# A change to a kernel

A Trainium2 kernel in raw Bass. Each change is traced through the code before it is run; then its result is given, and at the end why.

## The inputs

From the reference program:

~~~python
D_MODEL = 1024
BATCH = 1
SEQ = 256
DEPTH = 2
N_A = DEPTH // 2
N_B = DEPTH - N_A
HEAD_DIM = 64
MIX_WIDTH = D_MODEL
MEM_HEADS = 4
MEM_WIDTH = MEM_HEADS * HEAD_DIM
MEM_LEN = 256
CONV_CH = MIX_WIDTH - MEM_WIDTH
CONV_K = 3
NSA_HEADS = CONV_CH // HEAD_DIM
NSA_KV_GROUPS = 2
NSA_HPG = NSA_HEADS // NSA_KV_GROUPS
N_BRANCH = 3
NSA_Q_WIDTH = NSA_HEADS * HEAD_DIM
NSA_GATE_WIDTH = NSA_HEADS * N_BRANCH
CMP_LEN = 32
CMP_STRIDE = 16
CMP_HIDDEN = 256
SEL_BLOCK = 64
SEL_TOPK = 16
N_LOCAL_SEL = 2
WINDOW = 512
Q_BLOCK = 128
REL_BUCKETS = 32
REL_MAX_DIST = 1024
FF_DIM = 4 * D_MODEL
EPS = 1e-6
NEG = -1e30
FORCE_SCORE = 1e4
DEPTH_2 = 1
CHUNK = 64
NORM_EPS = 1e-6
RWKV_HEAD = 64
RWKV_WIDTH = D_MODEL
RWKV_HEADS = RWKV_WIDTH // RWKV_HEAD
DECAY_LORA = 64
AAA_LORA = 64
GATE_LORA = 128
RWKV_GN_EPS = 64e-5
RWKV_SPLITS = (RWKV_WIDTH, 2 * RWKV_WIDTH, 3 * RWKV_WIDTH, 3 * RWKV_WIDTH + DECAY_LORA, 3 * RWKV_WIDTH + DECAY_LORA + AAA_LORA)
SSD_WIDTH = 2 * D_MODEL
def setup_inputs(seed=0):
    out = dict(first_inputs(seed))
    for name, value in second_inputs(seed + 1).items():
        if name != "x":
            out[name + "_2"] = value
    return out
def setup_inputs(seed=0):
    import zlib
    import numpy as np
    out = dict(_drawn_inputs(seed))
    spreads = {}
    factors = {'b_q_gain': 5.214,
     'k_gain': 3.906,
     'mem_norm': 4.303,
     'mem_q_gain': 8.0,
     'mem_k_gain': 4.683,
     'b_gate_2': 3.558,
     'rwkv_w_decay_2': 4.713,
     'rwkv_k_k_2': 8.729,
     'rwkv_ln_g_2': 5.847,
     'rwkv_ln_b_2': 8.0,
     'ssd_norm_g_2': 3.428,
     'b_router_group_2': 38.469,
     'b_router_expert_2': 42.945,
     'cmp_pos': 2.811,
     'rwkv_r_k_2': 4.353,
     'ffn_norm_g_2': 4.361}
    for name, (base, spread) in spreads.items():
        noise = np.random.default_rng([zlib.crc32(name.encode()), seed]).standard_normal(out[name].shape)
        drawn = base * np.exp(spread * noise) if base else spread * noise
        out[name] = jnp.asarray(drawn.astype(out[name].dtype))
    for name, factor in factors.items():
        out[name] = (out[name] * factor).astype(out[name].dtype)
    return out
~~~

## The kernel

This version passes the check below. Parts that the changes do not touch are left out, as marked.

~~~python
from contextlib import ExitStack, contextmanager
import numpy as np
import concourse.bass as bass
from concourse import mybir
F32 = mybir.dt.float32
F32R = mybir.dt.float32r
BF16 = mybir.dt.bfloat16
I32 = mybir.dt.int32
ALU = mybir.AluOpType
ACT = mybir.ActivationFunctionType
AX = mybir.AxisListType
P = 128
S = 256
NT = S // P
D = 1024
KD = D // P
# ... lines 17 to 35 left out
CT = 64
CH = S // CT
R_COLS = 3 * RW + 2 * LORA + P
SW = 2048
SH = SW // HD
SG = 4
# ... lines 42 to 55 left out
def constants():
# ... lines 57 to 59 left out
    parts["minus_half"] = np.full((P, 32), -0.5)
# ... lines 61 to 95 left out
def three(pe, dst, left, right, start, stop):
    inside = not (start or stop)
    pe.matmul(dst, left[0], right[0], start=start, stop=False, skip_group_check=inside)
    pe.matmul(dst, left[0], right[1], start=False, stop=False, skip_group_check=inside)
    return pe.matmul(dst, left[1], right[0], start=False, stop=stop, skip_group_check=inside)
class Turning:
    def __init__(self, x, bank, ident, part, gain, turned, led, left):
        self.x, self.bank, self.ident, self.part, self.gain = x, bank, ident, part, gain
# ... lines 104 to 134 left out
        _, kc, cols = self.src[n]
# ... lines 136 to 141 left out
        before = [u for u in range(n - RING, -1, -RING) if self.src[u] is not None][:1]
        assert not before or before[0] < end
        if before and before[0] in self.done:
# ... lines 145 to 152 left out
def program(nc, a, out, at, dumps=()):
    with ExitStack() as ctx:
# ... lines 155 to 161 left out
        def sem(name):
            used.append(nc.alloc_semaphore(name=f"{name}_{len(seen)}_{len(used)}"))
# ... lines 164 to 177 left out
        ps = ctx.enter_context(nc.psum_tensor("ps", [P, 8, 512], F32))
# ... lines 179 to 246 left out
        def keep_warm(pe, n, bank=7):
# ... lines 248 to 250 left out
        def stage(name, n_jobs, produce, consume, on_vector=lambda j: j % 2 == 0, uses=(), loads=(), ahead=0):
            full, free_v, free_a = sem(name + "_full"), sem(name + "_free_v"), sem(name + "_free_a")
# ... lines 253 to 257 left out
            with meeting() as block:
                @block.tensor
                def _(pe):
                    for j in range(n_jobs):
# ... lines 262 to 264 left out
                        produce(pe, j, bank(j)).then_inc(full, 1)
                    for u, j in dict(uses).items():
                        stream.done[u] = (full, j + 1)
                @block.vector
                def _(dve):
                    chain = Chain(dve, chain_v)
                    for j in range(n_jobs):
                        if on_vector(j):
                            dve.wait_ge(full, j + 1)
                            consume(dve, j, bank(j), chain, True).then_inc(free_v, 1)
                @block.scalar
                def _(act):
                    chain = Chain(act, chain_a)
                    for j in range(n_jobs):
                        if not on_vector(j):
                            act.wait_ge(full, j + 1)
# ... lines 281 to 289 left out
        def split_stage(name, units, consume, src, pair=None, depth=3, on_vector=lambda j: j % 2 == 0, loads=(),
                        act_then=None, dve_then=None, on_pool=None, early=None, ahead=0, warm_after=0, turning=None):
            full, used, free_v, free_a = (sem(f"{name}_{s}") for s in ("full", "used", "free_v", "free_a"))
            w_hi, w_lo, h_hi, h_lo = (sem(f"{name}_{s}") for s in ("w_hi", "w_lo", "h_hi", "h_lo"))
# ... lines 294 to 301 left out
            whole = [], []
            n_full = n_used = 0
            for _, _, products in units:
                n_used += 1
                whole[1].append((used, n_used))
                done = [p[0] for p in products if p[6]]
                whole[0].append(done)
                n_full += len(done)
                n_used += not done
                whole[1].append((full, n_full) if done else (used, n_used))
            with ExitStack() as on:
# ... lines 313 to 317 left out
                def piece(n):
                    u = units[n // 2][0]
                    raw = stream.view(u)[:, (n % 2) * half_chunks:(n % 2 + 1) * half_chunks, :]
                    cols = stream.src[u][2]
                    return raw, [p[:, n % depth, 0:half_chunks * cols].rearrange("p (k c) -> p k c", c=cols)
                                 for p in w_split]
# ... lines 324 to 327 left out
                def programme(split_w, split_h, empty, later=None, split_next=None, turn=None):
                    for n in range(min(depth, n_pieces)):
                        for s in steps(n):
                            if own and n < len(groups):
                                split_h(n, s)
                            split_w(n, s)
# ... lines 334 to 336 left out
                    for n in range(len(units)):
                        for p in (2 * n + depth, 2 * n + 1 + depth):
                            if p < n_pieces:
                                split_w(p, slice(0, half_chunks))
# ... lines 341 to 344 left out
                        for j in whole[0][n]:
                            empty(j)
                        if later:
                            for j in whole[0][n - 1] if n else ():
                                later(j)
                    if later:
                        for j in whole[0][-1]:
                            later(j)
                with meeting() as block:
# ... lines 354 to 358 left out
                    def _(pe):
                        keep_warm(pe, 8)
                        for n, (u, first_chunk, products) in enumerate(units):
                            for half in range(2):
                                _, w = piece(2 * n + half)
                                for step, (job, kind, c0, width, t, first, last) in \
                                        [(s, p) for s in steps(2 * n + half) for p in products]:
                                    if job == products[0][0]:
                                        pe.wait_ge(w_lo, after(2 * n + half, step))
                                        if own:
                                            g = groups.index(first_chunk + half * half_chunks)
                                            pe.wait_ge(h_lo, after(g, step))
# ... lines 371 to 373 left out
                                    for k in range(step.start, step.stop):
# ... lines 375 to 378 left out
                                        if kind == "feature":
                                            mm = three(pe, bank(job)[:, 0:S], wk, [p[:, c, :] for p in pair],
                                                       start=begin, stop=end)
                                        else:
                                            mm = three(pe, bank(job)[:, 0:width],
                                                       [p[:, c, t * P:(t + 1) * P] for p in pair], wk,
                                                       start=begin, stop=end)
                                    if last and half == 1:
                                        mm.then_inc(full, 1)
# ... lines 388 to 396 left out
                    def _(act):
                        chain = Chain(act, chain_a)
                        def split_w(n, s):
                            u = units[n // 2][0]
                            act.wait_ge(stream.sems[u % RING], stream.need[u])
                            if n >= depth:
                                act.wait_ge(*whole[1][n - depth])
                            raw, w = piece(n)
                            act.activation(w[0][:, s, :], raw[:, s, :], ACT.Copy).then_inc(w_hi, 1)
# ... lines 406 to 408 left out
                        def empty(j):
                            if not on_vector(j):
                                act.wait_ge(full, j + 1)
# ... lines 412 to 420 left out
                        programme(split_w, split_h, empty, split_next=split_next,
                                  turn=turning and (lambda: turning.scalar(act)))
                    @block.vector
                    def _(dve):
                        chain = Chain(dve, chain_v)
                        def split_w(n, s):
                            dve.wait_ge(w_hi, after(n, s))
                            raw, w = piece(n)
                            dve.tensor_tensor(w[1][:, s, :], raw[:, s, :], w[0][:, s, :].bitcast(F32), ALU.subtract)\
                                .then_inc(w_lo, 1)
                        def split_h(g, s):
                            dve.wait_ge(h_hi, after(g, s))
                            c = slice(groups[g] + s.start, groups[g] + s.stop)
                            dve.tensor_tensor(pair[1][:, c, :], src[:, c, :], pair[0][:, c, :].bitcast(F32),
                                              ALU.subtract).then_inc(h_lo, 1)
                        def empty(j):
                            if on_vector(j):
                                dve.wait_ge(full, j + 1)
# ... lines 439 to 447 left out
                        programme(split_w, split_h, empty, later if dve_then else None, split_next,
                                  turning and (lambda: turning.vector(dve)))
                    @block.sync
                    def _(sp):
                        for dst, source in loads:
                            sp.dma_start(dst, source).then_inc(loaded, 16)
                        for n, (u, _, _) in enumerate(units):
                            stream.done[u] = (w_lo, 2 * (n + 1) + 2)
# ... lines 456 to 510 left out
        for name, _, n in gain_rows:
# ... lines 512 to 526 left out
        rows_landed = ctx.enter_context(nc.semaphore("rows_landed"))
        def opening(mem, rows, table, hb, kn, kv, sq, st):
            squared, diag, stat = sb("open_squared", [P, NT, D], on=opened), \
                sb("open_diag", [P, 2, NT, P], on=opened), sb("open_stat", [P, 2, 2, NT], on=opened)
# ... lines 531 to 537 left out
            full, kv_v, kv_a, k_squares, k_sums, k_added, k_roots, k_scaled, k_made, k_turned = \
                (sem("open_" + s) for s in ("full", "kv_v", "kv_a", "k_squares", "k_sums", "k_added", "k_roots",
# ... lines 540 to 545 left out
            with meeting() as block:
# ... lines 547 to 568 left out
                def _(sp):
# ... lines 570 to 572 left out
                    for l in range(2):
                        stream.done[u0 + l] = (full, NT * (l + 1))
# ... lines 575 to 591 left out
                def _(act):
# ... lines 593 to 607 left out
                    for l in range(2):
                        act.wait_ge(full, NT * l + 2)
# ... lines 610 to 620 left out
                def _(dve):
# ... lines 622 to 644 left out
                    def take_kv(l):
                        dve.wait_ge(full, NT * l + 1)
# ... lines 647 to 683 left out
                def _(pe):
                    def turn_rows(i, bank, c0):
                        pe.transpose(ps[:, bank, c0:c0 + P], rows[:, i, :], ident).then_inc(rows_turned, 1)
                    def project_memory(j):
# ... lines 688 to 690 left out
                        token_tile(pe, u0 + l, 0, 2 * MW, t, ps[:, j]).then_inc(full, 1)
# ... lines 692 to 1094 left out
        def mlp(layer, h_near, h_far, w_first):
# ... lines 1096 to 1104 left out
            ups, rest, rect, squared, hid_hi, hid_lo, downs, closed, w_hi, w_lo = \
                (sem(f"mlp{layer}_{s}") for s in ("ups", "rest", "summed", "squared", "hid_hi", "hid_lo", "downs",
                                                  "closed", "w_hi", "w_lo"))
            nm = UC // P
            nb = nm // 2
            with ExitStack() as on:
# ... lines 1111 to 1131 left out
                with meeting() as block:
                    @block.tensor
                    def _(pe):
                        def unit_products(i, b, first=False):
                            w = [[piece_slot(p, b * pieces + half) for p in w_split] for half in range(2)]
                            pe.wait_ge(w_lo, i * (body * pieces) + (b * pieces + 2))
                            for m0 in range(0, nm, 2):
                                for m, k in [(m0 + m, 4 * half + k) for half in range(2) for m in range(2)
                                             for k in range(4)]:
                                    if first and k == 4 and m == 0:
                                        pe.wait_ge(turning.left, KD // 2)
                                    hi, lo = (p[:, k % 4, m * P:(m + 1) * P] for p in w[k // 4])
                                    if k:
                                        pe.matmul(ps[:, m, 0:S], lo, h_part(k)[:, 0:S], start=False, stop=False,
                                                  skip_group_check=True)
                                    mm = pe.matmul(ps[:, m], hi, h_part(k), start=(k == 0),
                                                   stop=(k == KD - 1), skip_group_check=True)
                                    if not k:
                                        pe.matmul(ps[:, m, 0:S], lo, h_part(k)[:, 0:S], start=False, stop=False,
                                                  skip_group_check=True)
                                mm.then_inc(ups, 1)
                            for half in range(2):
                                j = b * pieces + 2 + half
                                w = [piece_slot(p, j) for p in w_split]
                                pe.wait_ge(w_lo, i * (body * pieces) + (j + 1))
                                pe.wait_ge(hid_lo, i * (body * nb) + (b * nb + half + 1))
                                for k in range(2):
                                    f = 2 * half + k
                                    for t in range(NT):
                                        for h in range(2):
                                            mm = three(pe, acc(t, h), [p[:, f, t * P:(t + 1) * P] for p in hid],
                                                       [p[:, k, h * UC:(h + 1) * UC] for p in w],
                                                       start=first and f == 0, stop=False)
                                mm.then_inc(downs, 1)
                        turning.tensor(pe)
                        for b in range(body):
                            unit_products(0, b, first=b == 0)
                        with pe.Fori(1, trips) as i:
                            for b in range(body):
                                unit_products(i, b)
                        close_sums(pe, closed)
                    @block.scalar
                    def _(act):
# ... lines 1175 to 1183 left out
                        def turn(i, b, last=False):
                            for m in range(nb):
                                done = i * (body * nb) + (b * nb + m + 1)
# ... lines 1187 to 1210 left out
                    def _(dve):
                        def split(i, j):
                            jj = j % (body * pieces)
                            dve.wait_ge(w_hi, i * (body * pieces) + (j + 1))
                            dve.tensor_tensor(piece_slot(w_split[1], jj), raw_piece(jj),
                                              piece_slot(w_split[0], jj).bitcast(F32), ALU.subtract).then_inc(w_lo, 1)
                        def turn(i, b, last=False):
                            for m in range(nb):
                                done = i * (body * nb) + (b * nb + m + 1)
# ... lines 1220 to 1231 left out
                        dve.tensor_copy(begun[:, 1:2], c_("noughts")[0:1, 0:1]).then_inc(w_lo, 2)
# ... lines 1233 to 1251 left out
                    def _(sp):
                        stream.prefetch(sp, u0)
                        with sp.Fori(0, trips - 1) as i:
                            for n in range(RING):
                                sp.wait_ge(w_lo, i * (body * pieces) + 2 * (n + 1))
                                sp.dma_start(stream.view(u0 + n), (up_v, down_v)[n % 2][i + 1, n // 2])\
                                    .then_inc(stream.sems[n], 16)
                        for n in range(RING):
                            stream.done[u0 + n_units - RING + n] = (w_lo, (trips - 1) * body * pieces + 2 * (n + 1))
# ... lines 1261 to 1724 left out
        def rwkv_prepare(on, lora, r, k, v, w_da, w_g, qr, bh, kh, kk, carry, bonus, gate):
# ... lines 1726 to 1732 left out
            (kk_made, opened, squared, up, up_out, lengths, rooted, inverted, spread, khat, centred, exps, chain_v,
             chain_p) = (sem("rw_" + n) for n in ("kk_made", "opened", "squared", "up", "up_out", "lengths", "rooted",
# ... lines 1735 to 1748 left out
            with meeting() as block:
                @block.tensor
                def _(pe):
                    keep_warm(pe, 9)
                    pe.wait_ge(opened, 1)
# ... lines 1754 to 1800 left out
                def _(act):
                    act.activation(lora[0:LORA, 0, :], lora[0:LORA, 0, :], ACT.Tanh).then_inc(opened, 1)
# ... lines 1803 to 1835 left out
                def _(dve):
# ... lines 1837 to 1847 left out
                    whole = sums[:, :, CT - 1].rearrange("p (c n) -> p c n", n=CH)
                    chain(dve.tensor_tensor(carry[:, :, :], mids, whole, ALU.subtract))
# ... lines 1850 to 1887 left out
        def rwkv_chunks(on, v, r, k, gate, bonus, qr, bh, kh, kk, carry):
# ... lines 1889 to 1944 left out
            def products(pe, g, p, s):
                bank = lambda b: ps[:, 4 * p + b].rearrange("p (u n) -> p u n", n=CT)
                last = s == n_steps - 1
                for u in range(per):
                    i = g * per + u
                    for hp in range(2):
# ... lines 1951 to 1953 left out
                        elif s % 2:
# ... lines 1955 to 2020 left out
            def sequence(pe, n, s, p):
                for c in range(own * p, own * (p + 1)):
# ... lines 2023 to 2025 left out
                    for hp in range(2):
# ... lines 2027 to 2031 left out
                        elif s == 1:
# ... lines 2033 to 2054 left out
            with meeting() as block:
# ... lines 2056 to 2072 left out
                def _(dve):
                    chain = Chain(dve, work)
                    wide = lambda z: z.unsqueeze(2).broadcast_to([P, RC, HD])
                    def step(n, s, p):
# ... lines 2077 to 2080 left out
                        elif s == 1:
# ... lines 2082 to 2085 left out
                            by_head = lambda z: z.rearrange("p (c f) -> p c f", c=own)
                            last = dve.tensor_tensor(by_head(states[:, (n + 1) % 2, p, :]), by_head(src),
                                                     carry[:, own * p:own * (p + 1), n:n + 1]
                                                     .broadcast_to([P, own, HD]), ALU.mult)
                        last.then_inc(seq_taken, 1)
                    def centre(n):
                        dve.wait_ge(y_out, 2 * n + 2)
                        chain(dve.tensor_reduce(st[:, 0], y[:, n], AX.X, ALU.add))
                        chain(dve.tensor_scalar(st[:, 0], st[:, 0], 1.0 / HD, None, ALU.mult))
                        dve.tensor_tensor(y[:, n], y[:, n], wide(st[:, 0]), ALU.subtract).then_inc(centred, 1)
                    def spread(n):
                        dve.wait_ge(squared, n + 1)
                        chain(dve.tensor_reduce(st[:, 1], sq, AX.X, ALU.add))
                        dve.tensor_scalar(st[:, 1], st[:, 1], 1.0 / HD, GN_EPS, ALU.mult, ALU.add).then_inc(spun, 1)
                    def finish(n):
                        dve.wait_ge(rooted, n + 1)
                        chain(dve.reciprocal(st[:, 0], st[:, 2]))
                        chain(dve.tensor_tensor(y[:, n], y[:, n], wide(st[:, 0]), ALU.mult))
                        chain(dve.tensor_tensor(y[:, n], y[:, n], gate[:, n], ALU.mult))
                        chain(dve.tensor_tensor(y[:, n], y[:, n], extra[:, n], ALU.add))
                    for n in range(CH):
                        for s in range(3):
                            for p in range(2):
                                if (n, s, p) in at_step:
                                    step(n, s, p)
                            if n:
                                (centre, spread, finish)[s](n - 1)
                    for part in (centre, spread, finish):
                        part(CH - 1)
                @block.scalar
                def _(act):
                    def outcome(n):
                        for p in range(2):
                            act.wait_ge(y_made, 2 * n + p + 1)
                            act.activation(y[:, n, own * p:own * (p + 1), :],
                                           ps[:, 4 * p + 3, 0:UC // 2].rearrange("p (c f) -> p c f", c=own), ACT.Copy)\
                                .then_inc(y_out, 1)
                    def spread(n):
                        act.wait_ge(centred, n + 1)
                        if n:
                            act.wait_ge(spun, n)
                        act.activation(sq, y[:, n], ACT.Square).then_inc(squared, 1)
                        act.wait_ge(spun, n + 1)
                        act.activation(st[:, 2], st[:, 1], ACT.Sqrt).then_inc(rooted, 1)
                    for n in range(CH):
                        outcome(n)
                        spread(n)
        def ssd(keep):
            HG = SH // SG
            GW = SW // SG
            with ExitStack() as on:
                bc = sb("ssd_bc", [P, 2 * SG, S], on=on)
                xs = sb("ssd_x", [P, NT, SW], on=on)
                dt_tok = sb("ssd_dt_tok", [P, 2, NT, SH], on=on)
                u0, ud = unit["xbc"], unit["dt"]
                with ExitStack() as on2:
                    dts = sb("ssd_dt", [SH, 6, S], on=on2)
                    xT = sb("ssd_xT", [P, SW // P, S], on=on2)
                    nx, nb = SW // P, 2 * SG
                    n_raw = 3
                    raws = sb("ssd_raw", [P, n_raw, S], on=on2)
                    part = lambda j: xT[:, j, :] if j < nx else bc[:, j - nx, :]
                    chunk_bank = lambda j: ps[:, (j // 2) % 6, (j % 2) * S:(j % 2 + 1) * S]
                    full, raw_out, tapped, tap_chain, opened, x_turned, xs_out = \
                        (sem("xbc_" + s) for s in ("full", "raw_out", "tapped", "tap_chain", "opened", "x_turned", "xs_out"))
                    dt_full, dt_in, work, acted, dt_made, dt_turned, dt_taken, row_out = \
                        (sem("dt_" + s) for s in ("full", "in", "work", "acted", "made", "turned", "taken", "row_out"))
                    w_hi, w_lo, h_hi, h_lo = (sem("xbc_" + s) for s in ("w_hi", "w_lo", "h_hi", "h_lo"))
                    h_pair = [sb("xbc_h_" + s, [P, KD, S], F32R, on=on2) for s in ("hi", "lo")]
                    w_pair = [sb("xbc_w_" + s, [P, 2, KD * S], F32R, on=on2) for s in ("hi", "lo")]
                    def piece(n):
                        raw = stream.view(u0 + n // 2)[:, :, (n % 2) * S:(n % 2 + 1) * S]
                        return raw, [w[:, n % 2, :].rearrange("p (k c) -> p k c", c=S) for w in w_pair]
                    whole = slice(0, KD)
                    begun = [slice(0, KD // 2), slice(KD // 2, KD)]
                    z_, e_, u_, d_, l_, out_ = (dts[:, i, :] for i in range(6))
# ... lines 2162 to 2181 stand in the diff
                                for t in range(NT):
                                    if i4:
                                        pe.wait_ge(xs_out, 2 * i4 + t - 1)
                                    for i in range(4):
                                        mm = pe.transpose(ps[:, 6 + t, i * P:(i + 1) * P],
                                                          xT[:, i4 * 4 + i, t * P:(t + 1) * P], ident)
# ... lines 2188 to 2197 stand in the diff
                                for t in range(NT):
                                    lo = (i * NT + t) * SH
                                    mm = pe.transpose(ps[:, 6, lo:lo + SH], src[:, t * P:(t + 1) * P], ident[0:SH, 0:SH])
                            mm.then_inc(dt_turned, 1)
                            pe.wait_ge(xs_out, nx // 2)
                            keep_warm(pe, 24)
                        @block.scalar
                        def _(act):
                            def split_w(n, s):
                                if n < 2:
# ... lines 2208 to 2214 stand in the diff
                                act.activation(h_pair[0][:, s, :], hT[:, s, :], ACT.Copy).then_inc(h_hi, 1)
# ... lines 2216 to 2231 stand in the diff
                                    act.activation(xs[:, t, i4 * 512:(i4 + 1) * 512], ps[:, 6 + t], ACT.Copy)\
                                        .then_inc(xs_out, 1)
                            act.wait_ge(dt_in, 1)
                            act.activation(e_, z_, ACT.Abs).then_inc(acted, 1)
                            act.wait_ge(acted, 1)
                            act.activation(e_, e_, ACT.Exp, scale=-1.0).then_inc(acted, 1)
# ... lines 2238 to 2258 stand in the diff
                            dve.tensor_scalar(z_, ps[0:SH, 7, 0:S], ssd_cols[:, 0:1], None, ALU.add).then_inc(dt_in, 1)
                            def split_w(n, s):
                                dve.wait_ge(w_hi, n + 2 if s.stop == KD else 1)
                                raw, w = piece(n)
                                dve.tensor_tensor(w[1][:, s, :], raw[:, s, :], w[0][:, s, :].bitcast(F32), ALU.subtract)\
                                    .then_inc(w_lo, 1)
                            for i, s in enumerate(begun):
                                dve.wait_ge(h_hi, i + 1)
                                dve.tensor_tensor(h_pair[1][:, s, :], hT[:, s, :], h_pair[0][:, s, :].bitcast(F32),
                                                  ALU.subtract).then_inc(h_lo, 1)
                                split_w(0, s)
                            split_w(1, whole)
                            taps = Chain(dve, tap_chain)
                            def other_taps(j):
                                dve.wait_ge(raw_out, j + 1)
                                d = part(j)
                                for tap in (2, 1, 0):
                                    back = 3 - tap
                                    last = dve.scalar_tensor_tensor(d[:, back:], raws[:, j % n_raw, 0:S - back],
                                                                    col("ssd_conv_w", tap * (nx + nb) + j), d[:, back:],
                                                                    ALU.mult, ALU.add)
                                    if tap:
                                        taps(last)
                                last.then_inc(tapped, 1)
                            def widths():
                                chain = Chain(dve, work)
                                dve.wait_ge(acted, 3)
                                chain(dve.tensor_scalar(u_, e_, 1.0, None, ALU.add))
                                chain(dve.tensor_scalar(d_, u_, -1.0, None, ALU.add))
                                chain(dve.tensor_scalar(out_, d_, 0.0, None, ALU.is_equal))
                                chain(dve.tensor_tensor(out_, out_, e_, ALU.mult))
                                chain(dve.tensor_scalar(d_, d_, 1e-30, None, ALU.max))
                                dve.wait_ge(acted, 4)
                                chain(dve.reciprocal(u_, d_))
                                chain(dve.tensor_tensor(e_, e_, u_, ALU.mult))
                                chain(dve.tensor_tensor(e_, e_, l_, ALU.mult))
                                chain(dve.tensor_tensor(e_, e_, out_, ALU.add))
                                chain(dve.tensor_scalar(z_, z_, 0.0, None, ALU.max))
                                chain(dve.tensor_tensor(z_, z_, e_, ALU.add))
                                chain(dve.tensor_scalar(d_, z_, ssd_cols[:, 2:3], -1.0, ALU.mult, ALU.mult))
# ... lines 2299 to 2313 stand in the diff
                        @block.sync
                        def _(sp):
                            stream.done[ud] = (dt_full, 1)
                            for n in range(6):
                                stream.done[u0 + n] = (w_lo, 2 * (n + 1) + 1)
                            stream.prefetch(sp, u0 + 3)
                            sp.wait_ge(dt_made, 1)
                            sp.dma_start(acs_row, u_).then_inc(row_out, 16)
                            stream.prefetch(sp, u0 + 6)
                            sp.wait_ge(row_out, 16)
                uz = unit["z"]
                assert GW == UC and HG * 2 == NT * KD
                HH = HG // 2
                n_gc = GW // P
                y_pair = [sb("ybT_" + s, [P, SW // P, S], F32R, on=keep, side="right") for s in ("hi", "lo")]
                u_out = sb("ssd_u", [P, 2, NT, GW], on=on)
                acs = sb("ssd_acs", [P, 2, HH, S], on=on)
                cb = sb("ssd_cb", [P, SG, 3 * P], on=on)
                xdt = sb("ssd_xdt", [P, 2, NT, GW], on=on)
                seg = sb("ssd_seg", [P, 2, 3 * P], on=on)
                dec = sb("ssd_dec", [P, 2, 3 * P], on=on)
                mix = sb("ssd_mix", [P, 2, 3 * P], on=on)
                xd = sb("ssd_xd", [P, 2, GW], on=on)
                junk = sb("ssd_junk", [P, NT, GW], on=on)
                st = sb("ssd_st", [P, 2, SG, NT], on=on)
                cb_made, cb_taken, rows_in, segs, decs, mixes, xdts, given, finished, chain_sem = \
                    (sem("ssd_" + s) for s in ("cb_made", "cb_taken", "rows_in", "segs", "decs", "mixes", "xdts",
                                               "given", "finished", "chain"))
                rows_in2, z_made, z_opened = sem("ssd_rows_in2"), sem("z_made"), sem("z_opened")
                sums, means, roots, normed, y_turned, y_hi, y_lo = \
                    (sem("sn_" + s) for s in ("sums", "means", "roots", "normed", "turned", "hi", "lo"))
                z_bank = lambda g, t: ps[:, 2 * (g % 2) + t]
                y_bank = lambda g, half: z_bank(g, 1 if g + 2 < SG else 1 - half)
                incl = c_("strict_incl")[:, P:]
                per_head = lambda z: z.rearrange("p (h d) -> p h d", d=HD)
                wide = lambda z: z.unsqueeze(2).broadcast_to([P, HG, HD])
                with meeting() as block:
                    @block.sync
                    def _(sp):
                        for q in range(2 * SG):
                            if q >= 2:
                                sp.wait_ge(segs, (q - 1) * HH)
                            sp.dma_start(acs[:, q % 2, :, :], bass.AP(acs_row.tensor, q * HH * S, [[0, P], [1, HH * S]])
                                         .rearrange("p (h s) -> p h s", h=HH)).then_inc((rows_in, rows_in2)[q % 2], 16)
                        for g in range(SG):
                            stream.done[uz + g] = (z_made, NT * (g + 1))
                        stream.prefetch(sp, uz + SG)
                    @block.tensor
                    def _(pe):
                        def turn_y(g, half):
                            pe.wait_ge(normed, NT * (g + 1))
                            pe.wait_ge(z_opened, NT * (g + 1))
                            if half:
                                pe.wait_ge(y_lo, 2 * g + 1)
                            for c in range(2):
                                for t in range(NT):
                                    mm = pe.transpose(y_bank(g, half)[:, c * S + t * P:c * S + (t + 1) * P],
                                                      u_out[:, g % 2, t, (2 * half + c) * P:(2 * half + c + 1) * P],
                                                      ident)
                            mm.then_inc(y_turned, 1)
# ... lines 2374 to 2408 left out
                    def _(act):
                        def open_z(g, t):
# ... lines 2411 to 2413 left out
                            act.activation(u_out[:, g % 2, t, :], z_bank(g, t), ACT.Silu).then_inc(z_opened, 1)
# ... lines 2415 to 2743 left out
        def experts_stage(h_tok, rank_col, more, landed_more, gate_parts, eye, rows_stored, final_row, final_landed,
# ... lines 2745 to 2753 left out
            with ExitStack() as on:
# ... lines 2755 to 2773 left out
                names = ("selected", "gathered", "h_in", "grown", "grown_out", "turned", "opened", "hid_ready",
                         "lowered", "y_out", "y_rest", "spread_made", "spread_ready", "closed")
                (selected, gathered, h_in, grown, grown_out, turned, opened, hid_ready, lowered, y_out, y_rest,
# ... lines 2777 to 2790 left out
                with meeting() as block:
# ... lines 2792 to 2853 left out
                    def _(act):
                        load_flag("act", act)
                        def expert(i, b):
# ... lines 2857 to 2859 left out
                            act.activation(opened_sb[:, :, :], turned_gate, ACT.Silu).then_inc(opened, 1)
# ... lines 2861 to 2871 left out
                    def _(dve):
# ... lines 2873 to 2893 left out
                        def expert(i, b, last=False):
                            if not last:
                                select(i, b + 1)
                            dve.wait_ge(opened, i * body + (b + 1))
# ... lines 2898 to 2977 left out
        def late_experts(flags, row, landed_row, stored):
# ... lines 2979 to 2983 left out
            grown, opened, hid_ready, downs, weighed, rows_landed = \
                (sem("late_" + s) for s in ("grown", "opened", "hidden", "downs", "weighed", "rows_landed"))
            landed = [sem(f"late_landed_{s}") for s in range(RING)]
            nm = DE // P
            nb = nm // 2
# ... lines 2989 to 2991 left out
            with ExitStack() as on:
# ... lines 2993 to 3001 left out
                with nc.Block() as block:
                    @block.tensor
                    def _(pe):
                        with pe.If(flags["pe"] > 0):
# ... lines 3006 to 3009 left out
                            with pe.Fori(0, trips) as i:
                                for b in range(body):
# ... lines 3012 to 3025 left out
                                    for f in range(nm):
                                        if f % 2 == 0:
                                            pe.wait_ge(hid_ready, i * (body * nb) + (b * nb + f // 2 + 1))
# ... lines 3029 to 3036 left out
                    def _(act):
                        with act.If(flags["act"] > 0):
                            with act.Fori(0, trips) as i:
                                for b in range(body):
                                    for m in range(nb):
                                        act.wait_ge(grown, i * (body * 2 * nb) + (b * 2 * nb + m + 1))
                                        act.activation(both(act_, m), ps[:, m], ACT.Silu).then_inc(opened, 1)
# ... lines 3044 to 3050 left out
                    def _(dve):
                        with dve.If(flags["dve"] > 0):
                            dve.wait_ge(rows_landed, 16)
                            with dve.Fori(0, trips) as i:
                                rows_i = gates[:, bass.ds(i * body, body), :]
                                for b in range(body):
                                    for m in range(nb):
                                        dve.wait_ge(opened, i * (body * nb) + (b * nb + m + 1))
# ... lines 3059 to 3061 left out
                                        dve.wait_ge(weighed, i * (body * nb) + (b * nb + m + 1))
                                        dve.wait_ge(grown, i * (body * 2 * nb) + (b * 2 * nb + nb + m + 1))
# ... lines 3064 to 3080 left out
                    def _(sp):
                        def load(n, i):
# ... lines 3083 to 3085 left out
                            else:
# ... lines 3087 to 3090 left out
                                else:
                                    sp.wait_ge(grown, j * (body * 2 * nb) + (b * 2 * nb + (kind + 1) * nb))
# ... lines 3093 to 3116 left out
        with ExitStack() as on:
            kn = sb("mem_kn", [P, 2, NT, MW], on=on)
            with ExitStack() as opened:
                opening(sb("mem", [P, NT, D], on=opened), sb("rows", [P, 3, P], on=opened),
                        sb("table", [NBK + 1, NH], on=opened), sb("dist_rows", [NH, 512], on=opened), kn,
                        sb("mem_kv", [P, 2, NT, 2 * MW], on=opened), sb("mem_sq", [P, 2, NT, MW], on=opened),
                        sb("mem_st", [P, 2, 2, NT, MH], on=opened))
# ... lines 3124 to 3202 left out
~~~

## The check

Each version is built for the chip and then run in the instruction-level simulator with its race detector on. The run must end, and the outputs must be finite and agree with the reference within bounds. A version can fail by a data race, a semaphore race, a deadlock, NaN or inf, wrong values, a read of memory that it has not written, or a refusal by the build. The simulator fills memory that was never written with NaN and refuses most reads of bytes that still belong to an earlier tile. The race detector takes semaphore waits and drains, with what follows from them, as order. Queue order serves between TensorE's matmuls and transposes, except in the row-tile case below; on another engine it does not order a compute instruction's write after an earlier compute instruction's read, whatever the distance. It also counts as data races, when nothing orders them, two engines on one PSUM bank and 32-partition quadrant, reads included; two matmuls from different row tiles of one tiling mode into one bank and quadrant; and two Pool instructions in which different Q7 cores both read or both write the same 16 partitions, the cores being counted from each operand's start partition. A wait on an engine's compute instruction covers its earlier compute instructions. Most reads of SBUF or PSUM bytes last written under another tensor's name are refused, padding included.

## Change 1, to the kernel above

~~~diff
--- before.py
+++ after.py
@@ -2162,20 +2162,19 @@
                     with meeting() as block:
                         @block.tensor
                         def _(pe):
-                            def unit_products(unit_n):
-                                for n in (2 * unit_n, 2 * unit_n + 1):
-                                    if n >= 6:
-                                        pe.wait_ge(raw_out, 2 * (n - 5))
-                                    _, w = piece(n)
-                                    for i in range(2):
-                                        for k in range(KD):
-                                            if n == 0 and i == 0 and k in (0, KD // 2):
-                                                pe.wait_ge(h_lo, 1 + k // (KD // 2))
-                                                pe.wait_ge(w_lo, 1 + k // (KD // 2))
-                                            elif n and i == 0 and k == 0:
-                                                pe.wait_ge(w_lo, n + 2)
-                                            mm = three(pe, chunk_bank(2 * n + i), [p[:, k, i * P:(i + 1) * P] for p in w],
-                                                       [p[:, k, :] for p in h_pair], start=(k == 0), stop=(k == KD - 1))
+                            def piece_products(n):
+                                if n >= 6:
+                                    pe.wait_ge(raw_out, 2 * (n - 5))
+                                _, w = piece(n)
+                                for i in range(2):
+                                    for k in range(KD):
+                                        if n == 0 and i == 0 and k in (0, KD // 2):
+                                            pe.wait_ge(h_lo, 1 + k // (KD // 2))
+                                            pe.wait_ge(w_lo, 1 + k // (KD // 2))
+                                        elif n and i == 0 and k == 0:
+                                            pe.wait_ge(w_lo, n + 2)
+                                        mm = three(pe, chunk_bank(2 * n + i), [p[:, k, i * P:(i + 1) * P] for p in w],
+                                                   [p[:, k, :] for p in h_pair], start=(k == 0), stop=(k == KD - 1))
                                     mm.then_inc(full, 1)
                             def turn_x(i4):
                                 pe.wait_ge(opened, 4 * i4 + 4)
@@ -2188,10 +2187,10 @@
                                     mm.then_inc(x_turned, 1)
                             stream.arrived(pe, ud)
                             feature_chunk(pe, ud, 0, SH, ps[0:SH, 7, 0:S]).then_inc(dt_full, 1)
-                            for n in range(6):
-                                unit_products(n)
-                                if 1 <= n <= nx // 4:
-                                    turn_x(n - 1)
+                            for n in range((nx + nb) // 2):
+                                piece_products(n)
+                                if n >= 4 and n % 2 == 0:
+                                    turn_x(n // 2 - 2)
                             pe.wait_ge(dt_made, 1)
                             pe.wait_ge(xs_out, nx // 2 - 1)
                             for i, src in enumerate((z_, u_)):
@@ -2208,7 +2207,7 @@
                                     act.wait_ge(stream.sems[u0 % RING], stream.need[u0])
                                 else:
                                     act.wait_ge(stream.sems[(u0 + n // 2) % RING], stream.need[u0 + n // 2])
-                                    act.wait_ge(full, n - 1)
+                                    act.wait_ge(full, 2 * (n - 1))
                                 raw, w = piece(n)
                                 act.activation(w[0][:, s, :], raw[:, s, :], ACT.Copy).then_inc(w_hi, 1)
                             for s in begun:
@@ -2216,16 +2215,15 @@
                                 split_w(0, s)
                             split_w(1, whole)
                             def first_tap(j):
-                                act.wait_ge(full, j // 2 + 1)
+                                act.wait_ge(full, j + 1)
                                 if j >= n_raw:
                                     act.wait_ge(tapped, j - n_raw + 1)
                                 act.activation(part(j), chunk_bank(j), ACT.Identity, bias=col("ssd_conv_b", j),
                                                scale=col("ssd_conv_w", 3 * (nx + nb) + j))
                                 act.activation(raws[:, j % n_raw, :], chunk_bank(j), ACT.Copy).then_inc(raw_out, 1)
-                            def open_unit(n):
-                                for j in range(4 * n, 4 * n + 4):
-                                    act.wait_ge(tapped, j + 1)
-                                    act.activation(part(j), part(j), ACT.Silu).then_inc(opened, 1)
+                            def open_chunk(j):
+                                act.wait_ge(tapped, j + 1)
+                                act.activation(part(j), part(j), ACT.Silu).then_inc(opened, 1)
                             def take_x(i4):
                                 for t in range(NT):
                                     act.wait_ge(x_turned, 2 * i4 + t + 1)
@@ -2238,21 +2236,17 @@
                             act.activation(ssd_cols[:, 2:3], ssd_cols[:, 1:2], ACT.Exp).then_inc(acted, 1)
                             act.wait_ge(work, 1)
                             act.activation(l_, u_, ACT.Ln).then_inc(acted, 1)
-                            for n in range(6):
-                                if n:
-                                    for j in range(4 * n - 4, 4 * n):
-                                        first_tap(j)
-                                if n + 1 < 6:
-                                    split_w(2 * n + 2, whole)
-                                if n:
-                                    open_unit(n - 1)
-                                if 2 <= n <= nx // 4 + 1:
-                                    take_x(n - 2)
-                                if n + 1 < 6:
-                                    split_w(2 * n + 3, whole)
-                            for j in range(20, 24):
-                                first_tap(j)
-                            open_unit(5)
+                            for n in range((nx + nb) // 2):
+                                if 2 * (n + 2) < nx + nb:
+                                    split_w(n + 2, whole)
+                                for j in (2 * n, 2 * n + 1):
+                                    first_tap(j)
+                                    if n:
+                                        open_chunk(j - 2)
+                                if n >= 4 and n % 2 == 0:
+                                    take_x(n // 2 - 2)
+                            for j in range(nx + nb - 2, nx + nb):
+                                open_chunk(j)
                         @block.vector
                         def _(dve):
                             dve.wait_ge(dt_full, 1)
@@ -2299,15 +2293,11 @@
                                 chain(dve.memset(l_, 1.0))
                                 dve.tensor_tensor_scan(u_, l_, d_, 0.0, ALU.mult, ALU.add).then_inc(dt_made, 1)
                             widths()
-                            for n in range(6):
-                                if n:
-                                    for j in range(4 * n - 4, 4 * n):
-                                        other_taps(j)
-                                if n + 1 < 6:
-                                    split_w(2 * n + 2, whole)
-                                    split_w(2 * n + 3, whole)
-                            for j in range(20, 24):
-                                other_taps(j)
+                            for n in range((nx + nb) // 2):
+                                if 2 * (n + 2) < nx + nb:
+                                    split_w(n + 2, whole)
+                                for j in (2 * n, 2 * n + 1):
+                                    other_taps(j)
                             dve.wait_ge(dt_turned, 1)
                             dve.tensor_copy(dt_tok[:, :, :, :], ps[:, 6, 0:2 * NT * SH]
                                             .rearrange("p (i t h) -> p i t h", i=2, t=NT))
~~~

### Trace

Step 1. The hunks, in diff order.
- PE products: `unit_products(unit_n)` becomes `piece_products(n)`. `for i in range(2)` moves from column 36 to 32, while the context line `mm.then_inc(full, 1)` stays at column 36. This touches `full`, `raw_out`, `w_lo`, `h_lo`, and banks 0 to 5 through `chunk_bank`.
- PE loop: 12 pieces, with `turn_x(n // 2 - 2)` at n = 4, 6, 8, 10 (banks 6 and 7).
- ACT `split_w`: the `full` target changes from n-1 to 2*(n-1).
- ACT `first_tap`: the `full` target changes from j//2+1 to j+1. `open_unit` becomes `open_chunk`.
- ACT main loop: one split per piece, two taps, lagging opens, and `take_x` at 4, 6, 8, 10.
- DVE main loop: one split per piece, then two `other_taps`.

Step 2. Constants: SW = 2048, so nx = 16. SG = 4, so nb = 8. That gives 24 chunks and 12 pieces. `chunk_bank(j)` is bank (j//2)%6, columns (j%2)*256 onward. Chunks 2n and 2n+1 of piece n therefore lie in the same bank, n%6, in its two halves, over all 128 partitions.

Step 3. How often does `full` rise? The increment used to stand beside `for i`, giving one per piece. With `for i` at column 32, column 36 is the body of the i loop and a sibling of `for k`. The count is now one per chunk: piece 0 gives 1 and 2, piece 5 gives 11 and 12, piece 11 gives 23 and 24. The indentation supports the new targets numerically.

Step 4. Are the weight slots reused safely? Piece n uses slot n%2, last read by piece n-2. `act.wait_ge(full, 2 * (n - 1))` for n = 2 waits for 2 (piece 0 whole), for n = 6 for 10 (pieces 0 to 4), and for n = 11 for 20 (pieces 0 to 9). DVE writes the low half after `w_hi` n+2, and that increment comes behind the ACT wait. `w_hi` is 1 and 2 from `begun`, 3 for piece 1, 4 for piece 2. PE waits `w_lo` n+2 for the same numbering. Slot reuse is ordered.

Step 5. Is a product bank overwritten before it is emptied? Piece 6 goes to bank 0 and waits `raw_out` 2, which follows the reads of chunks 0 and 1. Piece 11 goes to bank 5 and waits 12, after chunks 10 and 11. `raw_out` sits on the second activation of `first_tap`, and a wait on it covers the first. The six-piece cycle is ordered.

Step 6. Does ACT read a bank while PE still writes its other half? `first_tap(2n)` waits only for `full` 2n+1, which fires when the even chunk is done. PE goes straight on to i = 1, chunk 2n+1, in the same bank with no wait in between. The old target j//2+1 meant both chunks. The new target alone does not separate them, so the lines ahead of each tap decide.

Step 7. Trip n = 0: `split_w(2, whole)` runs first and waits `full` 2, so both chunks of bank 0 are finished before `first_tap(0)`. Middle trip n = 5: `split_w(7)` waits 12, and chunks 10 and 11 are complete. Trip n = 9: 2*(9+2) = 22 is below 24, so `split_w(11)` waits 20, and chunks 18 and 19 are complete. In general `split_w(n + 2)` waits for 2n+2, exactly both chunks, so trips 0 to 9 are protected by that wait.

Step 8. Trip n = 10: 2*(10+2) = 24 is not below 24, so there is no split. ACT's next line is `first_tap(20)`: `act.wait_ge(full, 21)`, then `act.wait_ge(tapped, 18)`, then an Identity activation reading `chunk_bank(20)`, which is bank 10%6 = 4, columns 0 to 255. After its 21st increment PE runs i = 1 of piece 10, 24 matmuls into bank 4, columns 256 to 511.
- The latest `full` value ACT required earlier is 20.
- `tapped` 18 comes from DVE after `raw_out` 18, and DVE's latest split by then is piece 10 behind `w_hi` 12, itself behind `full` 18. Neither says anything of chunk 21.
- In the other direction, PE's only bank wait for piece 10 is `raw_out` 10, taken before chunk 20. Between chunks 20 and 21 it waits on nothing.
- `take_x(3)` and its `x_turned` wait come after both taps of this trip.
So the ACT read of bank 4 and the PE write of bank 4 are unordered in the same four quadrants.

Step 9. Does the column split help? The Trainium skill's PSUM page states that two engines on one bank and quadrant collide even at disjoint columns. The check counts the same pair as a race. The columns do not close it.

Step 10. Trip n = 11 repeats it. `first_tap(22)` waits `full` 23 while PE writes chunk 23, both in bank 5. The preceding trip's `take_x(3)` waits on `turn_x(3)`, which PE issues before piece 11, so it orders nothing about chunk 23.

Step 11. Is there a cycle that would stop the run before that? `turn_x(0)` at PE n = 4 needs `opened` 4, reached in ACT trip 2 after `full` 6 (pieces 0 to 2). `turn_x(3)` at n = 10 needs `opened` 16, reached in ACT trip 8 after `full` 18. PE has passed piece 8 by then. `take_x(0)` in ACT trip 4 needs piece 4 and `turn_x(0)`, and piece 4 was split in trip 2. `open_chunk(j-2)` needs `tapped` j-1, which DVE reaches after `raw_out` j-1. That increment is two chunks old. DVE's `split_w(n+2)` needs ACT's split, which precedes ACT's taps of that trip. No cycle appears.

Step 12. The raw ring and the rest: `first_tap(j)` waits `tapped` j-2 before reusing slot j%3, so chunk j-3 is consumed. `stream.done` at 2*(n+1)+1 still matches `w_lo` for both pieces of a unit. Bank 6 for the dt transposes still follows `xs_out` 7. Operands and shapes are unchanged, so there is nothing new for the build to refuse.

Step 13. Weighing: the slots, counts and progress hold. The one fault is the narrowed `full` target in the last two trips, where no split carries the wider wait. It is first met as ACT reading bank 4 for chunk 20 beside PE writing chunk 21. No semaphore orders the pair on any schedule, and ACT wakes exactly as PE begins the second half if it is waiting there. The forecast is a PSUM bank race; otherwise the values would come out right.

Verdict before the run: it fails with a data race (chance of passing: 6 in 100).

### Result

The version failed with a data race.

~~~text
PsumBankConflict: PSUM bank conflict (core 0): Activation READ(ps) and the earlier PE WRITE(ps) both use PSUM bank 4, partitions 0-31, and nothing orders them: the earlier instruction is PE instruction #6453 and engine Activation is only synchronized with PE instructions through #6433.
Prior Instruction I-9406 :  PE Matmult out=[dt.float32@ps_set+2304:[[4096, 128], [1, 256]]] in=[dt.float32r@xbc_h_lo_set+1536:[[2048, 128], [1, 256]], dt.float32r@xbc_w_hi_set+1664:[[4096, 128], [1, 128]]] start_tensor_calc=False stop_tensor_calc=False tile_size=(128, 128) tile_position=(0, 0) 
Current Instruction I-9677 : ACT Activation wait:S[xbc_tapped_138_2]>=18 out=[dt.float32@ssd_bc_set+1024:[[2048, 128], [1, 256]]] in=[dt.float32@ps_set+2048:[[4096, 128], [1, 256]], dt.float32@cols_set+214:[[384, 128], [1, 1]], dt.float32@cols_set+348:[[384, 128], [1, 1]], 0] func=ActivationFunctionType.Identity 
~~~

## Trying a fix

Step 8 found this. ACT at `tapped` 18 reads bank 4, columns 0 to 255 (`ps_set+2048`, chunk 20), while PE #6453 writes chunk 21 at `ps_set+2304`. The wait in `first_tap` has to cover both chunks of the bank, which also mends chunk 22.

~~~diff
--- before.py
+++ after.py
@@ -2216,5 +2216,5 @@
                             split_w(1, whole)
                             def first_tap(j):
-                                act.wait_ge(full, j + 1)
+                                act.wait_ge(full, 2 * (j // 2) + 2)
                                 if j >= n_raw:
                                     act.wait_ge(tapped, j - n_raw + 1)
~~~

`first_tap(20)` and `first_tap(21)` now wait for 22, the last two taps for 24, so PE has finished the bank. The total is 24, so every target is reachable. Piece 11 needs `raw_out` 12, `w_lo` 13 and, through `turn_x(3)`, `opened` 16, none of which waits on chunk 22. Trips 0 to 9 already waited that far in `split_w`. The small remaining risk is a hidden fault in the new order of pieces. Chance of passing: 94 in 100.

The patched version passed the check.

The run confirms that the pair is ordered, and the check found no further fault in the new order of pieces; the patched version was not run on a chip. The patch cures the fault. It gives up the overlap of an even chunk's tap with the odd chunk's products in trips 10 and 11, the only trips that had it. `chunk_bank` is another place: chunks in flight could take separate banks, with the `raw_out` wait adjusted.

## Why change 1 failed

Two engines may not use one PSUM bank and quadrant together, even at disjoint columns; the rule stands in the stated check and in the Trainium skill's PSUM page. Before the change, `full` rose once per piece, so the target `j // 2 + 1` covered both chunks of the bank. A chip would be harmed when the accesses overlap: the same page gives a collision error and wrong data to colliding readers (not run).

The trace in hindsight. The forecast was right, and step 8 decided it. The PE operands, `xbc_h_lo_set+1536` and `xbc_w_hi_set+1664`, are k = 6 of the second half, inside the 24 matmuls that step 8 counts. The message settles step 9's column question, and steps 6 and 7 correctly show why trips 0 to 9 are covered. Step 10's pair in bank 5 (chunks 22 and 23) was not reached by the failing run; in the patched version both taps of that piece wait for `full` 24, so the pair is ordered there too.

To carry over. When a completion count is refined from a pair of PSUM chunks to each chunk, check whether the two chunks share a bank and quadrant. If they do, another engine's read of one must still be ordered against the write of the other. Test the last trips too, where a guarded prefetch may no longer supply the wider wait.
